# A change to a kernel

A Trainium2 kernel in raw Bass. Each change is traced through the code before it is run; then its result is given, and at the end why.

## The inputs

From the reference program:

~~~python
D_MODEL = 2048
BATCH = 1
SEQ = 128
DEPTH = 1
DEC_BATCH = 1
DEC_SEQ = 512
PAST_LEN = 128
GRID_W = 64
HEAD_DIM = 128
N_DIFF_HEADS = 8
DIFF_QK_DIM = HEAD_DIM // 2
N_GQA_HEADS = 8
N_GQA_KV_HEADS = 2
GQA_GROUP = N_GQA_HEADS // N_GQA_KV_HEADS
MIX_WIDTH = (N_DIFF_HEADS + N_GQA_HEADS) * HEAD_DIM
DIFF_QK_W = N_DIFF_HEADS * 2 * DIFF_QK_DIM
DIFF_V_W = N_DIFF_HEADS * HEAD_DIM
GQA_Q_W = N_GQA_HEADS * HEAD_DIM
GQA_KV_W = N_GQA_KV_HEADS * HEAD_DIM
IN_PROJ_W = 2 * DIFF_QK_W + DIFF_V_W + GQA_Q_W + 2 * GQA_KV_W
N_EXPERTS = 16
CAPACITY_FACTOR = 2
D_EXPERT = D_MODEL // 2
Q_BLOCK = 128
ROPE_THETA = 10000.0
NORM_EPS = 1e-6
N_MOD = 6
kernel_name = "hybrid_diff_gqa_ec_diffusion_step"
~~~

The reference program's inputs, by name, type and shape:

~~~text
x_prompt: float32 [1, 128, 2048]
x_sample: float32 [1, 512, 2048]
c: float32 [1, 2048]
cache_diff_k: float32 [1, 1, 128, 8, 2, 64]
cache_diff_v: float32 [1, 1, 128, 8, 128]
cache_gqa_k: float32 [1, 1, 128, 2, 128]
cache_gqa_v: float32 [1, 1, 128, 2, 128]
c_ctx: float32 [2048]
norm1_g: float32 [1, 2048]
norm2_g: float32 [1, 2048]
w_mod: float32 [1, 2048, 12288]
b_mod: float32 [1, 12288]
w_in: float32 [1, 2048, 4608]
w_out: float32 [1, 2048, 2048]
diff_lambda_q1: float32 [1, 64]
diff_lambda_k1: float32 [1, 64]
diff_lambda_q2: float32 [1, 64]
diff_lambda_k2: float32 [1, 64]
diff_subln_g: float32 [1, 128]
gqa_q_norm_g: float32 [1, 128]
gqa_k_norm_g: float32 [1, 128]
w_router: float32 [1, 2048, 16]
w_expert_gate: float32 [1, 16, 2048, 1024]
w_expert_up: float32 [1, 16, 2048, 1024]
w_expert_down: float32 [1, 16, 1024, 2048]
final_norm_g: float32 [2048]
~~~

## The kernel

This version passes the check below. Parts that the changes do not touch are left out, as marked.

~~~python
import math
from contextlib import ExitStack
import numpy as np
import concourse.bass as bass
from concourse import mybir
from concourse.alu_op_type import AluOpType as ALU
F32 = mybir.dt.float32
F32R = mybir.dt.float32r
BF16 = mybir.dt.bfloat16
U32 = mybir.dt.uint32
ACT = mybir.ActivationFunctionType
AX = mybir.AxisListType.X
P = 128
D = 2048
KC = D // P
LAT, CTX = 512, 128
TOK = LAT + CTX
NT = TOK // P
# ... lines 19 to 27 left out
NE = 16
DE = 1024
CL, CX = 2 * LAT // NE, 2 * CTX // NE
CAP = CL + CX
# ... lines 32 to 36 left out
HALF = 1024
# ... lines 38 to 45 left out
CXP = 32
# ... lines 47 to 51 left out
PARTS = [(0, 2), (2, 4), (6, 4), (10, 4), (14, 2)]
PART_CHUNKS = [2 * size for _, size in PARTS]
PART_AT = [sum(PART_CHUNKS[:i]) for i in range(len(PARTS) + 1)]
GROUPS = ["A0", "A1", "A2", "A3", "A4", 2, 3, 4]
N_MODA = 2 * KC
# ... lines 57 to 97 left out
    at, after = {}, []
# ... lines 99 to 114 left out
def make_steps():
    def mods(*ns):
        return [("mod", n) for n in ns]
    def first(*ks):
# ... lines 119 to 147 left out
    later, c = [], N_MODA
    for o, b in enumerate(ORDER):
        for k in range(12 if o == 0 else 0, KC):
# ... lines 151 to 155 left out
            later = [(i - 1, s) for i, s in later]
            steps += [s for i, s in later if i == 0]
            later = [x for x in later if x[0] > 0]
# ... lines 159 to 192 left out
    assert piece == N_HALF and c == N_PAIRED and not later
# ... lines 194 to 202 left out
XP = [s for s in STEPS if s[0] in ("cvec", "vectors", "bmod", "paired", "cache", "x", "rows", "cols")]
# ... lines 204 to 213 left out
def build(nc, a, laid, outs):
# ... lines 215 to 219 left out
    with ctx:
# ... lines 221 to 238 left out
        def rounded_views(stage, runs):
            views, at_word = {}, 0
            with ExitStack() as laid:
                for name, offset, count, words in sorted(runs, key=lambda r: r[1]):
                    if offset > at_word:
                        laid.enter_context(nc.sbuf_tensor(f"{stage}_below_{name}", [P, offset - at_word], F32R))
                    views[name] = [laid.enter_context(nc.sbuf_tensor(f"{stage}_{name}{i}", [P, words], F32R))
# ... lines 246 to 324 left out
        tok_row = at(W0 + 4608, LAT)[0:CL, :]
        spread = at(W0 + 4096, CL)
        picked = at(W0 + 4096 + CL, CX)
        xstage = at(H0 + 2064, KC, CAP)
        xL = at(H0 + 3344, KC, CL)
        xC = at(H0 + 4368, KC, CXP)
        sg = [at(W0 + NB, NB), at(W0 + 2 * NB, NB), at(W0 + 6400, NB)]
# ... lines 332 to 338 stand in the diff
        xrow_out = at(H0 + 4880, D)
        ctx_rows = at(H0 + 4880, 3 * NB)
        assert 4880 + D <= 6928 and L0 - SLOT == H0 + 8192
# ... lines 342 to 345 left out
        ident = sb("ident", [P, P])
# ... lines 347 to 352 left out
        modT = sb("modT", [P, 6, 2, KC])
# ... lines 354 to 373 left out
        r_picked = sb("r_picked", [CL, 1])
# ... lines 375 to 378 left out
        affT = at(E_LAST + NB, LAT // 2)[0:4 * NE, :]
        vals = at(W0 + LAT, CL)[0:4 * NE, :]
        idx = at(W0 + LAT + CL, CL)[0:4 * NE, :].bitcast(U32)
        idxf = at(W0 + LAT + 2 * CL, CL)[0:4 * NE, :]
        slots = at(W0 + LAT + 3 * CL, 2, 2, NE)[0:CL]
        later = at(W0 + LAT + 4 * CL, NE)[0:CL, :]
        moved = at(W0 + LAT + 4 * CL + NE, NE)[0:CL, :]
        flip = at(W0 + LAT + 5 * CL, CL)[0:CL, :]
        aff32 = at(W0 + 1024, TL, 2 * NE)
        assert LAT + 6 * CL <= 1024 and 2 * NE <= CL and 4 * NE == CL
        gateC = sb("gateC", [CAP, NE])
        idxC = sb("idxC", [CAP, NE + 1], U32)
        gcol = sb("gcol", [CAP, 1])
        tok_id = sb("tok_id", [P, 1])
        ssf = sb("ssf", [P, NT])
        ssr, rrow = ms2[0:CAP, 0:2], ms2[0:CAP, 2:3]
        rf = sb("rf", [P, NT])
        ps = ctx.enter_context(nc.psum_tensor("ps", [P, 8 * 512], F32))
        def bank(i, n=1):
            return ps[:, 512 * i:512 * (i + n)]
# ... lines 399 to 434 left out
        flip_ready = sem("flip_ready")
# ... lines 436 to 475 left out
        out_done = sem("out_done")
        out_taken = sem("out_taken")
# ... lines 478 to 488 left out
        route_ready = sem("route_ready")
        lexp_done = sem("lexp_done")
        route_turned = sem("route_turned")
        cols_ready = sem("cols_ready")
# ... lines 493 to 500 left out
        xC_ready = sem("xC_ready")
        t1_done = sem("t1_done")
# ... lines 503 to 563 left out
        def after_out(eng, i):
            if i % 8 == 7:
                eng.wait_ge(out_done, NT * (i // 8 + 1))
# ... lines 567 to 578 left out
            raw = at(OUT_AT[s] + i % 2 * HALF, HALF)
            return raw, parts_D["w_hi"][i % HI_D][:, :], parts_D[f"w_lo{s}"][0][:, i % 2 * HALF:(i % 2 + 1) * HALF]
        def three_products(eng, out, x_parts, w_parts, start, stop):
            (x_hi, x_lo), (w_hi, w_lo) = x_parts, w_parts
            eng.matmul(out, x_hi, w_hi, start=start, stop=False)
            eng.matmul(out, x_lo, w_hi, start=False, stop=False)
            return eng.matmul(out, x_hi, w_lo, start=False, stop=stop)
        def turned_piece(n, t):
            return x1[:, t, NB * n:NB * (n + 1)] if n < 3 else tail_T[t]
        def x_dram(t):
            return x_sample[0, P * t:P * (t + 1), :] if t < TL else x_prompt[0]
        def unit(u):
            t, j = SEQ[u]
            nc_, keys = (2 if j < DH else 1), (LAT + PAST if t < TL else 4 * CTX)
# ... lines 593 to 626 left out
        def S_both(u, keys):
            at0 = S_STEP - LAT - P if u == 0 else 0
# ... lines 629 to 634 left out
        def _(sp):
# ... lines 636 to 639 left out
            def mod_chunk(n):
                where, s, _ = mod_slot(n)
# ... lines 642 to 671 left out
            for cols, src in ((slice(DH * HD, VW), gv_d), (slice(0, NB), dv_d)):
                sp.dma_start(V[:, 0:TL, cols], src[0:LAT, :].rearrange("(t p) c -> p t c", p=P)).then_inc(v_in, 16)
                sp.dma_start(V[:, NT, cols], src[LAT:TOK, :]).then_inc(v_in, 16)
# ... lines 675 to 687 left out
            for c, us in ((13, (0,)), (14, (1,)), (15, (2, 3, 4, 5))):
                after_out(sp, 2 * c + 1)
                if c == 15:
                    sp.wait_ge(early_stored, 96)
                    sp.dma_start(ctx_rows, x1_d[LAT:TOK, 0:3 * NB]).then_inc(ctx_in, 16)
# ... lines 693 to 720 left out
        def _(pe):
# ... lines 722 to 725 left out
            def four_scored(u):
                _, _, comps, _, _, _ = unit(u)
# ... lines 728 to 734 left out
            def scores(u):
                t, j, comps, keys, kh, _ = unit(u)
# ... lines 737 to 757 left out
            for step in STEPS:
# ... lines 759 to 764 left out
                elif kind == "cvec":
                    pe.wait_ge(c_in, 32)
                    b = xp_bank(transposes_before(step))
                    pe.transpose(b[:, 0:32], vrows[:, :], ident[0:32, 0:32]).then_inc(xp_done, 1)
                elif kind == "vectors":
                    pe.wait_ge(small_in, 16 * N_SMALL)
                    b = xp_bank(transposes_before(step))
                    pe.transpose(b[:, 0:33], grows[:, :], ident[0:33, 0:33]).then_inc(xp_done, 1)
                elif kind == "bmod":
                    b = xp_bank(transposes_before(step))
                    pe.transpose(b[:, 0:96], brows[:, :], ident[0:96, 0:96]).then_inc(xp_done, 1)
# ... lines 776 to 789 left out
                elif kind == "cols":
                    pe.wait_ge(mod_copied, step[1] + 1)
                    b = xp_bank(transposes_before(step))
                    for g in range(PARTS[step[1]][1] if step[1] < len(PARTS) else 4):
                        cols = mstage[:, P * g:P * (g + 1)] if step[1] < len(PARTS) else by_pairs(mstage)[:, g // 2, g % 2, :]
                        mm = pe.transpose(b[:, P * g:P * (g + 1)], cols, ident[:, :])
                    mm.then_inc(xp_done, 1)
                elif kind == "x":
                    _, t, g = step
# ... lines 799 to 804 left out
                elif kind == "mod":
# ... lines 806 to 813 left out
                    if n < N_MODA and size == 4:
                        for r in range(2):
                            for c in range(4):
                                i, cols = 2 * r + c % 2, slice(NB // 2 * (1 - c // 2), NB // 2 * (2 - c // 2))
# ... lines 818 to 822 left out
                    for c in range(4):
                        x, w = cT[:, 2 * k + c % 2, :], quarter_views(n)[:, 2 * (c % 2) + 1 - c // 2, :]
                        mm = pe.matmul(bank(5)[32 * c:32 * (c + 1), :], x, w, start=(k == 0), stop=(k == size - 1),
                                       skip_group_check=True)
# ... lines 827 to 850 left out
                elif kind == "projk":
                    _, blk, k = step
                    o = ORDER.index(blk)
                    u = 8 * o + k // 2
                    _, w_hi, w_lo = half_b(u)
# ... lines 856 to 870 left out
                elif kind == "rows":
                    _, blk, t = step
# ... lines 873 to 880 left out
            def prob_transposes(u):
                t, j, comps, keys, _, _ = unit(u)
# ... lines 883 to 889 left out
                if keys > 4 * P:
# ... lines 891 to 893 left out
                    mm = pe.transpose(fifth_ps[:, 0:P], E[:, u % 2, 0, 4 * P:5 * P], ident[:, :])
                mm.then_inc(pt_done, 1)
            def values(u):
                t, j, comps, keys, kh, _ = unit(u)
# ... lines 898 to 902 left out
                if is_four(u):
                    for i, j in enumerate(four_heads(u)):
                        col = HD * key_head(j)
                        mm = pe.matmul(O_four[:, i, :], PT[:, u % 2, P * i:P * (i + 1)], V[:, NT, col:col + HD],
                                       start=True, stop=True, skip_group_check=True)
# ... lines 908 to 914 left out
            def out_transposes(t, r, b):
# ... lines 916 to 920 left out
                for h in range(4):
                    mm = pe.transpose(b[:, HD * h:HD * (h + 1)], orow_of(t)[:, 4 * r + h, :], ident[:, :])
# ... lines 923 to 945 left out
            def raw_transposes(n, t):
# ... lines 947 to 951 left out
                for c in range(4):
                    mm = pe.transpose(bank(5 + i % 2)[:, P * c:P * (c + 1)], rows[:, c // 2, c % 2, :], ident[:, :])
                mm.then_inc(rt_done, 1)
            def router(n, pair):
                tiles = [t for t in (2 * pair, 2 * pair + 1) if t < NT]
                pe.wait_ge(rt_taken, NT * n + tiles[-1] + 1)
                for r in range(2):
                    for g in range(2 * len(tiles)):
                        t, c = tiles[g // 2], 2 * r + g % 2
                        mm = pe.matmul(bank(7)[32 * g:32 * (g + 1), P * pair:P * (pair + 1)],
                                       wrm[:, 4 * n + c].rearrange("p v e -> p (v e)"),
                                       turned_piece(n, t)[:, P * c:P * (c + 1)], start=False, stop=(n == 3 and r == 1),
                                       skip_group_check=True)
                mm.then_inc(logits_done, len(tiles))
            for i in range(32):
                n, h = i // 8, i % 8
                _, w_hi, w_lo = half_d(i)
# ... lines 969 to 973 left out
                for t, j in turns:
# ... lines 975 to 977 left out
                    if e == 0 and n > 0:
                        pe.wait_ge(out_taken, NT * (n - 1) + t + 1)
# ... lines 980 to 982 left out
                    if e == HEADS - 1:
                        mm.then_inc(out_done, 1)
# ... lines 985 to 990 left out
                if i in LATE_SUM_AT:
# ... lines 992 to 994 left out
                    for v in range(2):
                        for c in range(4):
                            mm = pe.matmul(bank(7)[32 * c:32 * (c + 1), 3 * P:4 * P], row_sum(4 * v + q),
                                           late_acc[:, v, P * c:P * (c + 1)], start=(q == 0 and v == 0),
                                           stop=(q == 3 and v == 1), skip_group_check=True)
                    mm.then_inc(late_summed, 1)
                if i == 3:
                    pe.wait_ge(wr_in, 16)
                    for k in range(KC):
                        mm = pe.matmul(bank(5)[0:2, 0:NE], modT[:, 3, :, k], wr[:, k, :], start=(k == 0), stop=(k == KC - 1))
# ... lines 1005 to 1023 left out
            router(3, 2)
            pe.wait_ge(out_taken, 4 * NT)
            pe.wait_ge(cst_taken, 3)
            for t in range(NT):
# ... lines 1028 to 1034 stand in the diff
                mm = pe.matmul(bank(1)[half, P * (t % 2):P * (t % 2 + 1)], aff32[:, t, :], ident[:, :], start=True, stop=True,
                               skip_group_check=True)
            mm.then_inc(route_turned, 1)
            pe.wait_ge(rstd2_ready, 2)
            pe.wait_ge(rt_taken, 4 * NT)
            for t in range(NT):
                to = bank(6)[:, P * t:P * (t + 1)] if t < TL else bank(3)[:, 2 * P:3 * P]
# ... lines 1042 to 1049 stand in the diff
            for n, what in ((0, idxf), (1, vals)):
                pe.matmul(bank(7)[CL:CAP, 4 * P - 2 * NE + NE * n:4 * P - 2 * NE + NE * (n + 1)], what[:, 0:CX], ctx, start=True,
                          stop=True, skip_group_check=True)
            pe.matmul(bank(7)[0:CX, 4 * P - 3 * NE:4 * P - 2 * NE], idxf[:, 0:CX], ctx, start=True, stop=True,
                      skip_group_check=True).then_inc(route_turned, 1)
            for _ in range(6):
                pe.matmul(bank(0)[:, 0:P], ident[:, :], ident[:, :], start=True, stop=True, skip_group_check=True)
            pe.wait_ge(ctx_in, 16)
            pe.wait_ge(route_ready, 4)
            left, right = by_pairs(ctx_rows), by_pairs(x1[:, TL, 3 * NB:D])
# ... lines 1060 to 1066 stand in the diff
                    for half, rows in ((1, high), (0, low)):
                        mm = pe.matmul(bank(3)[0:CL, NE * (2 * half + n):NE * (2 * half + n + 1)], what, rows, start=True,
                                       stop=True, skip_group_check=True)
                mm.then_inc(route_turned, 1)
                pe.wait_ge(route_ready, 6)
                pe.wait_ge(flip_ready, 1)
# ... lines 1073 to 1080 stand in the diff
            def gathered_transposes(only):
                for g, (k0, n, b) in enumerate(FIRST):
                    if g not in only:
                        continue
                    pe.wait_ge(gathered, 16)
                    pe.wait_ge(spread_ready, 1)
                    for k in range(k0, k0 + n):
                        mm = pe.matmul(bank(b)[:, CL * (k - k0):CL * (k - k0 + 1)], xs_cols[:, k // 2, k % 2, :],
                                       spread[0:CL, :], start=True, stop=True, skip_group_check=True)
                    mm.then_inc(t1_done, 1)
            def landed(e, u):
                pe.wait_ge(xlanded[u % RING_U], e * (16 * (XCH // RING_E)) + 16 * (u // RING_U + 1))
            def token_round(g, e_rows, j, r, start, stop):
                w = halves(j + 1, r) + halves(j, r)
                for q in range(4):
                    mm = pe.matmul(bank(g)[32 * q:32 * q + 32, :], e_rows, w[q], start=start, stop=stop, skip_group_check=True)
# ... lines 1097 to 1107 left out
            def context_pair(i):
                for r in range(2):
                    k = 2 * i + r
                    mm = token_round(2, xC[:, k, :], 2 * i, r, k == 0, k == KC - 1)
                return mm
            def context_ahead(i):
                landed(0, i)
                pe.wait_ge(xC_ready, 2 * i + 2)
                context_pair(i)
            def down_round(b, qs, w_four, f):
                for q, g in enumerate(qs):
                    mm = pe.matmul(bank(b)[32 * q:32 * q + 32, :], hT[g][:, f, :], w_four[q], start=f == 0, stop=f == 7,
                                   skip_group_check=True)
# ... lines 1121 to 1128 left out
            def expert(e, first):
                for i in range(6):
                    if first and i in (0, 1, 3):
                        pe.wait_ge(xsT_ready, (0, 1, 1, 2)[i] + 1)
                    elif i == 0:
                        pe.wait_ge(xsT_ready, e * 3 + 3)
                    last = latent_pair(e, i, (0, 1))
                    if not first or i >= CTX_AHEAD:
                        last = context_pair(i)
# ... lines 1138 to 1143 stand in the diff
                if first:
                    pe.wait_ge(xC_ready, KC)
                context_pair(6).then_inc(xused, 2)
# ... lines 1147 to 1161 left out
                for f in range(3, 8):
                    if f % 2 == 0:
                        landed(e, 8 + f // 2)
                    mm = context_down(f)
                    if f == 7:
# ... lines 1167 to 1181 stand in the diff
                expert(e, False)
        @block.scalar
        def _(act):
# ... lines 1185 to 1212 left out
            def exps(u):
                t, j, comps, keys, _, scale = unit(u)
# ... lines 1215 to 1220 left out
                for c in range(comps):
                    ins = act.activation(E[:, u % 2, c, 0:keys], S_ps(u, c, keys), ACT.Exp,
                                         bias=nmax[:, u % 4, c:c + 1], scale=scale,
                                         accum_out=ssum[:, u % 4, c:c + 1])
                ins.then_inc(exp_done, 1)
            for step in STEPS:
# ... lines 1227 to 1239 left out
                elif kind == "x" and step[2] % 2 == 0:
                    _, t, g = step
# ... lines 1242 to 1245 left out
                elif kind == "modcopy":
                    mi = step[1]
                    act.wait_ge(mod_done, mi + 1 + mi // (len(GROUPS) - 1))
                    if mi > 0 and GROUPS[mi - 1] != 2:
                        act.wait_ge(xp_done, transposes_before(("cols", mi - 1)) + 1)
# ... lines 1251 to 1254 left out
                elif kind == "split":
                    u = step[1]
                    raw, w_hi, _ = half_b(u)
# ... lines 1258 to 1261 left out
                elif kind == "xsplit":
                    k = step[1]
                    if k in [k0 for k0, _ in PARTS]:
                        act.wait_ge(A1_ready, [k0 for k0, _ in PARTS].index(k) + 1)
                    for v, cols in ((0, slice(0, LAT)), (1, slice(LAT, TOK))):
                        ins = act.activation(parts_B["x_hi"][k][:, cols], xT[:, k, cols], ACT.Identity,
                                             bias=modT[:, 0, v, k:k + 1], scale=A1[:, v, k:k + 1])
# ... lines 1269 to 1271 left out
                elif kind == "rows":
                    _, blk, t = step
# ... lines 1274 to 1284 left out
                    else:
                        col = P * t if t < TL else LAT + PAST
# ... lines 1287 to 1290 left out
                elif kind == "cache":
# ... lines 1292 to 1294 left out
                    act.activation(kT[:, h0:h0 + n, LAT:LAT + PAST], b[:, 0:n * HD].rearrange("p (h t) -> p h t", h=n),
# ... lines 1296 to 1317 left out
            def high_out(i):
                raw, w_hi, _ = half_d(i)
# ... lines 1320 to 1326 left out
            for u in range(UNITS):
# ... lines 1328 to 1337 left out
                ins = act.activation(PT[:, u % 2, 0:min(keys, LAT)], four_ps[:, 0:min(keys, LAT)], ACT.Copy)
                if keys > LAT:
                    ins = act.activation(PT[:, u % 2, LAT:keys], fifth_ps[:, 0:keys - LAT], ACT.Copy)
# ... lines 1341 to 1380 left out
            def store_rows(n):
                cols = slice(NB * n, NB * (n + 1))
                for dst in (x1_d, acc_d):
                    act.dma_start(dst[:, cols].rearrange("(t p) n -> p t n", p=P), x1[:, :, cols]).then_inc(early_stored, 16)
# ... lines 1385 to 1394 left out
                        take_raw(NT * (n - 1) + t)
            for t in range(NT):
                squares(3, (t,))
# ... lines 1398 to 1409 stand in the diff
            act.dma_start(fgB, final_g.partition_broadcast(P)).then_inc(fg_in, 16)
            act.wait_ge(x_placed, NT)
            act.dma_start(G2[0:CL, :], mod_d[1, 0].partition_broadcast(CL)).then_inc(g2_in, 16)
            act.dma_start(G2[CL:CAP, :], mod_d[1, 1].partition_broadcast(CX)).then_inc(g2_in, 16)
# ... lines 1414 to 1419 left out
            for e in range(NE):
# ... lines 1421 to 1432 left out
                for n in range(2):
                    act.activation(xrow_out[CL:CAP, NB * n:NB * (n + 1)], bank(6)[CXP * n:CXP * n + CX, :], ACT.Copy)
# ... lines 1435 to 1437 left out
            for h in range(2):
                act.wait_ge(rows_ready, NE + h)
                act.wait_ge(f_squared, NT + h)
                act.activation(junkF[0:CAP, 0:2 * NB], xrow_out[0:CAP, 2 * NB * h:2 * NB * (h + 1)], ACT.Square,
                               accum_out=ssr[:, h:h + 1]).then_inc(f_squared, 1)
        @block.gpsimd
        def _(pool):
            def rows16(v):
                return v.rearrange("o (k p) -> (o k) p", p=P)
            pool.memset(ident[:, :], 0.0).then_inc(ident_half, 1)
            pool.wait_ge(ident_half, 1)
            pool.affine_select(out=ident[:, :], in_=ident[:, :], compare_op=ALU.not_equal, fill=1.0, base=0,
# ... lines 1450 to 1469 left out
            def mod_chunk(n):
                where, s, _ = mod_slot(n)
# ... lines 1472 to 1482 left out
            def half_load(j):
# ... lines 1484 to 1488 left out
                cols = slice(GROUPS[-1] * D + HALF * hf, GROUPS[-1] * D + HALF * (hf + 1))
                pool.dma_start(half_piece(j), w_mod_v[k, :, cols]).then_inc(piece_landed[j % 3], 16)
# ... lines 1491 to 1555 left out
            for t in range(NT):
                cols = slice(NB * 3, D)
                pool.wait_ge(x1_done, NT * 3 + t + 1)
                for dst, stored in ((x1_d, raw_stored), (acc_d, acc_stored)):
                    pool.dma_start(dst[P * t:P * (t + 1), cols], x1[:, t, cols]).then_inc(stored, 16)
# ... lines 1561 to 1564 left out
            pool.wait_ge(route_ready, 2)
            pool.memset(flip, 0.0).then_inc(ident_half, 1)
            pool.wait_ge(ident_half, 2)
            pool.affine_select(out=flip, in_=flip, compare_op=ALU.not_equal, fill=1.0, base=1 - CL,
                               pattern=[[1, CL]], channel_multiplier=1).then_inc(flip_ready, 1)
            pool.iota(tok_row, [[1, LAT]], base=0, channel_multiplier=0, allow_small_or_imprecise_dtypes=True)\
                .then_inc(flip_ready, 1)
            pool.wait_ge(out_done, 4 * NT)
            pool.wait_ge(raw_stored, N_STORED)
            pool.wait_ge(early_stored, 96)
            pool.wait_ge(cols_ready, 1)
            pool.sem_inc(row_free, 1)
            pool.indirect_dma_start(xs[0:CL, :], None, x1_d[:, :],
                                    bass.IndirectOffsetOnAxis(ap=idxC[0:CL, 0:1], axis=0)).then_inc(gathered, 16)
# ... lines 1579 to 1585 stand in the diff
                pool.wait_ge(rows_ready, e + 1)
                pool.indirect_dma_start(acc_d[:, :], bass.IndirectOffsetOnAxis(ap=idxC[:, e:e + 1], axis=0),
# ... lines 1588 to 1594 stand in the diff
                pool.wait_ge(fms_ready, t + 1)
                power(rf[:, t:t + 1], ssf[:, t:t + 1], 1, frstd_ready)
            pool.wait_ge(fms_ready, NT + 1)
            pool.tensor_tensor(rrow, ssr[:, 0:1], mhalf[0:CAP, 0:1], ALU.pow).then_inc(frstd_ready, 1)
            pool.wait_ge(rows_ready, NE + 2)
            pool.wait_ge(y_out, 16 * TL)
            pool.indirect_dma_start(y_sample[0], bass.IndirectOffsetOnAxis(ap=idxC[0:CL, NE - 1:NE], axis=0),
                                    xrow_out[0:CL, :], None).then_inc(scattered, 16)
            pool.wait_ge(c_out, 16)
            pool.indirect_dma_start(y_prompt[0], bass.IndirectOffsetOnAxis(ap=idxC[0:CX, NE:NE + 1], axis=0),
                                    xrow_out[CL:CAP, :], None).then_inc(scattered, 16)
        @block.vector
        def _(dve):
            steps = [0]
            def link(ins):
                steps[0] += 1
                ins.then_inc(dve_step, 1)
                dve.wait_ge(dve_step, steps[0])
# ... lines 1613 to 1621 left out
            def mean_squares(b):
                W, h = (KVH * HD, KVH) if b == 8 else (NB, NB // HD)
                for t in range(NT):
# ... lines 1625 to 1629 left out
                    ins = dve.tensor_reduce(ssg[:, t, 0:h], rz[:, 0:W].rearrange("p (h d) -> p h d", h=h), AX, ALU.add)
# ... lines 1631 to 1707 left out
            def maxima(u):
                t, j, comps, keys, _, scale = unit(u)
# ... lines 1710 to 1712 left out
                if is_four(u):
                    link(dve.tensor_reduce(four_stats(u)[0], four_scores(u), AX, ALU.max))
                    return
                S = S_both(u, keys) if comps == 2 else S_ps(u, 0, keys).rearrange("p (c k) -> p c k", c=1)
                link(dve.tensor_reduce(mx[:, 0:comps], S, AX, ALU.max))
# ... lines 1718 to 1722 left out
            def four_combine(u):
                probs = four_probs(u)
                _, total, inverse, factor = four_stats(u)
                dve.wait_ge(exp_done, u + 1)
                dve.wait_ge(probs_ready, u)
                link(dve.tensor_reduce(total, probs, AX, ALU.add))
# ... lines 1729 to 1736 left out
            def combine(u):
                t, j, comps, keys, _, _ = unit(u)
# ... lines 1739 to 1752 left out
            for step in STEPS:
# ... lines 1754 to 1779 left out
                elif kind == "x" and step[2] % 2 == 1:
                    _, t, g = step
# ... lines 1782 to 1804 left out
                elif kind == "lam":
                    link(dve.tensor_tensor(lamv[:, 0], lamv[:, 0], lamv[:, 1], ALU.mult))
                    dve.tensor_reduce(lams[:, :], lamv[:, 0], AX, ALU.add).then_inc(lam_sum, 1)
# ... lines 1808 to 1810 left out
                elif kind == "cols":
# ... lines 1812 to 1833 left out
                    for v in range(2):
                        dst, bias = modT[:, m, v, :], bmodT[:, KC * m:KC * (m + 1)]
# ... lines 1836 to 1853 left out
                elif kind == "xsplit":
                    k = step[1]
                    if k in [k0 for k0, _ in PARTS]:
                        dve.wait_ge(A1_ready, [k0 for k0, _ in PARTS].index(k) + 1)
# ... lines 1858 to 1925 left out
            def residual(n):
                for t in range(NT):
# ... lines 1928 to 1930 left out
                    dve.wait_ge(out_done, i + 1)
                    v = 0 if t < TL else 1
                    cols = slice(NB * n, NB * (n + 1))
                    if i > 0:
                        dve.wait_ge(x1_done, i)
                    dve.tensor_tensor(gtmp, bank(t), G1[:, v, cols], ALU.mult).then_inc(out_taken, 1)
                    dve.wait_ge(out_taken, i + 1)
                    dve.tensor_tensor(x1[:, t, cols], x1[:, t, cols], gtmp, ALU.add).then_inc(x1_done, 1)
# ... lines 1939 to 1955 left out
            for i in range(32):
# ... lines 1957 to 1963 left out
                if i == 30:
                    link(dve.memset(aff32[:, :, :], -1.0))
                    for m, (a0, v) in enumerate(((0, 0), (2 * NE * 2, 0), (0, 1))):
                        sel = ident[:, a0:a0 + 4 * NE].rearrange("p (c v e) -> p v e c", c=2, v=2)[:, v]
                        ins = dve.tensor_reduce(by_kind[:, m, :], sel, AX, ALU.add)
# ... lines 1969 to 1978 left out
                if i == 3:
                    dve.wait_ge(cst_done, 1)
                    dve.memset(ones[:, :], 1.0)
                    for v in range(2):
                        ins = dve.tensor_scalar(cst2[:, NE * v:NE * (v + 1)], bank(5)[0:2, 0:NE], ident[0:2, v:v + 1], None,
# ... lines 1984 to 1988 left out
                for _ in range(LATE_AT.get(i, 0)):
                    late_piece(late)
                    late += 1
            dve.wait_ge(out_done, 4 * NT)
            dve.memset(xC[:, :, :], 0.0).then_inc(xC_zero, 1)
            dve.wait_ge(x1_squared, 4 * NT)
            link(dve.tensor_reduce(ms2[:, :], ss2[:, :, :], AX, ALU.add))
# ... lines 1996 to 2006 left out
            link(dve.tensor_reduce(lmax[:, :], logit[:, :, :], AX, ALU.max))
            dve.tensor_tensor(logit[:, :, :], logit[:, :, :], bc(lmax[:, :], NE, 2), ALU.subtract).then_inc(route_ready, 1)
            dve.wait_ge(lexp_done, 1)
            link(dve.tensor_reduce(lmax[:, :], aff[:, :, :], AX, ALU.add))
# ... lines 2011 to 2014 left out
            ins.then_inc(route_ready, 1)
            dve.wait_ge(route_turned, 1)
            row = bank(1)[0:4 * NE, 0:LAT // 2]
            for r in range(CL // 8):
# ... lines 2019 to 2021 left out
                if r == CX // 8 - 1:
                    dve.tensor_copy(idxf[:, 0:CX], idx[:, 0:CX]).then_inc(route_ready, 1)
                if r == CX // 8:
                    dve.wait_ge(route_turned, 3)
                    dve.wait_ge(const_ready, 2)
                    dve.tensor_scalar(picked, bank(5)[:, 0:CX], tok_id[:, 0:1], rstd2[:, TL:TL + 1], ALU.is_equal, ALU.mult)\
                        .then_inc(route_ready, 1)
# ... lines 2029 to 2031 left out
            dve.tensor_copy(idxf[:, CX:CL], idx[:, CX:CL]).then_inc(route_ready, 1)
            dve.wait_ge(route_turned, 5)
            dve.tensor_copy(slots.rearrange("p h n e -> p (h n e)"), bank(3)[0:CL, 0:4 * NE]).then_inc(route_ready, 1)
            dve.wait_ge(route_ready, 6)
            dve.wait_ge(route_turned, 6)
            turned = bank(4)[0:CL, 0:2 * NE]
            dve.scalar_tensor_tensor(out=later, in0=turned[:, 0:NE], scalar=float(LAT // 2), in1=slots[:, 0, 0, :],
                                     op0=ALU.add, op1=ALU.subtract)
            link(dve.tensor_tensor(moved, turned[:, NE:2 * NE], slots[:, 0, 1, :], ALU.is_gt))
# ... lines 2041 to 2067 stand in the diff
                src = bank(b)[:, 0:n * CL].rearrange("p (k c) -> p k c", k=n)
                return dve.tensor_tensor(xstage[:, k0:k0 + n, lat], src, bc(A2[:, 0, k0:k0 + n], CL, 2), ALU.mult)
            def shifted_latents(ks):
                return dve.tensor_tensor(xL[:, ks, :], xstage[:, ks, lat], bc(modT[:, 3, 0, ks], CL, 2), ALU.add)
            def shifted(ks):
                shifted_latents(ks)
                return dve.tensor_tensor(xC[:, ks, 0:CX], xstage[:, ks, con], bc(modT[:, 3, 1, ks], CX, 2), ALU.add)
# ... lines 2075 to 2092 left out
            def gather_columns(e):
                for c in range(0, CAP, 8):
                    _, places = nc.values_load_multi_w_load_instructions(
                        bass.at_runtime_partition(offs[0:1, c:c + 8], e + 1), engines=[mybir.EngineType.DVE], min_val=0,
# ... lines 2097 to 2102 left out
            def expert_turn(e):
# ... lines 2104 to 2108 left out
                for n in range(2, 4):
                    ins = dve.tensor_copy(xrow_out[CL:CAP, NB * n:NB * (n + 1)], bank(6)[CXP * n:CXP * n + CX, :])
# ... lines 2111 to 2113 left out
                for h, taken, at_least in ((0, half_taken, e + 1), (1, y_taken, e + 2)):
                    cs = slice(2 * NB * h, 2 * NB * (h + 1))
                    dve.wait_ge(taken, at_least)
                    ins = dve.scalar_tensor_tensor(out=xrow_out[0:CAP, cs], in0=xrow_out[0:CAP, cs], scalar=gcol[:, 0:1],
                                                   in1=G2[0:CAP, cs], op0=ALU.mult, op1=ALU.mult)
# ... lines 2119 to 2125 stand in the diff
                    dve.wait_ge(t1_scaled, 1)
                else:
                    link(ins)
# ... lines 2129 to 2134 stand in the diff
                x_k = x1[:, t, :].rearrange("p (k c) -> p k c", k=KC)
                r_t = bank(6)[:, P * t:P * (t + 1)] if t < TL else bank(3)[:, 2 * P:3 * P]
                dve.tensor_tensor(x_k, x_k, bc(r_t, KC), ALU.mult).then_inc(x_normed, 1)
            dve.wait_ge(g2_in, 32)
            dve.wait_ge(x_normed, NT)
            dve.wait_ge(route_ready, 5)
# ... lines 2141 to 2145 left out
            def final_scale(t, cols=slice(0, D)):
                dve.wait_ge(frstd_ready, t + 1)
                return dve.scalar_tensor_tensor(out=finals[t][:, cols], in0=finals[t][:, cols], scalar=rf[:, t:t + 1],
                                                in1=fgB[:, cols], op0=ALU.mult, op1=ALU.mult)
# ... lines 2150 to 2158 left out
            for n in range(2, 4):
                ins = dve.tensor_copy(xrow_out[CL:CAP, NB * n:NB * (n + 1)], bank(6)[CXP * n:CXP * n + CX, :])
# ... lines 2161 to 2166 left out
            for h, taken, at_least in ((0, half_taken, NE), (1, y_taken, NE + 1)):
                cs = slice(2 * NB * h, 2 * NB * (h + 1))
                dve.wait_ge(taken, at_least)
                link(dve.scalar_tensor_tensor(out=xrow_out[0:CAP, cs], in0=xrow_out[0:CAP, cs], scalar=gcol[:, 0:1],
                                              in1=G2[0:CAP, cs], op0=ALU.mult, op1=ALU.mult))
                dve.tensor_tensor(xrow_out[0:CAP, cs], xrow_out[0:CAP, cs], xs[0:CAP, cs], ALU.add).then_inc(rows_ready, 1)
# ... lines 2173 to 2177 left out
            for h in range(2):
                cs = slice(2 * NB * h, 2 * NB * (h + 1))
                ins = dve.scalar_tensor_tensor(out=xrow_out[0:CAP, cs], in0=xrow_out[0:CAP, cs], scalar=rrow,
                                               in1=fgB[0:CAP, cs], op0=ALU.mult, op1=ALU.mult)
            ins.then_inc(rows_ready, 1)
def rope_tables():
    t = np.arange(LAT)
    row, col = (t // GRID_W).astype(np.float32), (t % GRID_W).astype(np.float32)
    cols = []
    for dim in (DQ, HD):
# ... lines 2188 to 2191 left out
        both = np.stack([ang, ang], axis=2)
        cols += [np.cos(both).reshape(LAT, dim), (np.sin(both) * sign).reshape(LAT, dim)]
    return np.concatenate(cols, axis=1).astype(np.float32)
# ... lines 2195 to 2202 left out
def by_blocks(w):
    rows, cols = np.asarray(w).shape[1:]
    v = np.asarray(w)[0].reshape(rows // (4 * P), 4, P, cols // NB, NB)
    return np.ascontiguousarray(v.transpose(3, 0, 2, 1, 4)).reshape(rows // (4 * P) * (cols // NB), P, 4, NB)
def by_units(gate, up, down):
    first = [np.asarray(w)[0].reshape(NE, KC // 2, P, 1, 2 * DE) for w in (gate, up)]
    last = np.asarray(down)[0].reshape(NE, DE // P // 2, 2, P, D).transpose(0, 1, 3, 2, 4)
    return np.ascontiguousarray(np.concatenate([np.concatenate(first, axis=3), last], axis=1)).reshape(NE, -1, P, 2 * D)
# ... lines 2211 to 2214 left out
_OUTS = [(1, CTX, D), (1, LAT, D), (1, 1, CTX, DH, 2, DQ), (1, 1, CTX, DH, HD), (1, 1, CTX, KVH, HD),
# ... lines 2216 to 2237 left out
~~~

## The check

Each version is built for the chip and then run in the instruction-level simulator with its race detector on. The run must end, and the outputs must be finite and agree with the reference within bounds. A version can fail by a data race, a semaphore race, a deadlock, NaN or inf, wrong values, a read of memory that it has not written, or a refusal by the build. The simulator fills memory that was never written with NaN and refuses most reads of bytes that still belong to an earlier tile. The race detector takes semaphore waits and drains, with what follows from them, as order. Queue order serves between TensorE's matmuls and transposes, except in the row-tile case below; on another engine it does not order a compute instruction's write after an earlier compute instruction's read, whatever the distance. It also counts as data races, when nothing orders them, two engines on one PSUM bank and 32-partition quadrant, reads included; two matmuls from different row tiles of one tiling mode into one bank and quadrant; and two Pool instructions in which different Q7 cores both read or both write the same 16 partitions, the cores being counted from each operand's start partition. A wait on an engine's compute instruction covers its earlier compute instructions. Most reads of SBUF or PSUM bytes last written under another tensor's name are refused, padding included.

## Change 1, to the kernel above

~~~diff
--- before.py
+++ after.py
@@ -332,7 +332,7 @@
         hid = [at(W0 + 3 * NB, DE // 4), at(W0 + 3 * NB + DE // 4, DE // 4), at(W0 + 6144, DE // 4)]
         assert W0 + 6400 + NB <= E_LAST
         FIRST = [(0, 2, 3), (2, 4, 7), (6, 6, 4), (12, 4, 5)]
-        CTX_AHEAD = 6
+        LISTS_AFTER, CTX_AHEAD = 1, 5
         hT = [at(H0 + 6928 + DE // 4 * g, 8, 32) for g in range(3)]
         row_of, tile_of, off_of = [at(H0 + 7696 + NE * i, NE)[0:CAP, :] for i in range(3)]
         offs = at(H0 + 7744, CAP)[0:NE, :].bitcast(U32)
@@ -1028,7 +1028,8 @@
                 mm = pe.matmul(bank(0)[:, NE * t:NE * (t + 1)], logits_T[:, P * (t // 2):P * (t // 2 + 1)],
                                by_kind[:, 2 if t == TL else t % 2, :], start=True, stop=True, skip_group_check=True)
             mm.then_inc(cst_done, 1)
-            pe.wait_ge(out_taken, 4 * NT)
+            for _ in range(10):
+                pe.matmul(bank(4)[:, 0:P], ident[:, :], ident[:, :], start=True, stop=True, skip_group_check=True)
             pe.wait_ge(route_ready, 2)
             for t in range(TL):
                 half = slice(2 * NE * (t // 2), 2 * NE * (t // 2 + 1))
@@ -1042,8 +1043,6 @@
                 mm = pe.matmul(to, r_rows[:, t, :], ident[:, :], start=True, stop=True, skip_group_check=True)
             mm.then_inc(route_turned, 1)
             low, high, ctx = (ident[0:4 * NE, NE * g:NE * (g + 1)] for g in (0, 2, 1))
-            for _ in range(14):
-                pe.matmul(bank(0)[:, 0:P], ident[:, :], ident[:, :], start=True, stop=True, skip_group_check=True)
             pe.wait_ge(route_ready, 3)
             pe.matmul(bank(5)[:, 0:CX], ctx[:, 0:1].broadcast_to([4 * NE, P]), idxf[:, 0:CX], start=True, stop=True,
                       skip_group_check=True).then_inc(route_turned, 1)
@@ -1060,7 +1059,8 @@
             for k in range(KC):
                 cols = left[:, k // 2, k % 2, :] if k < 12 else right[:, (k - 12) // 2, k % 2, :]
                 mm = pe.matmul(bank(0)[:, CX * k:CX * (k + 1)], cols, picked, start=True, stop=True, skip_group_check=True)
-            mm.then_inc(t1_done, 1)
+                if k in (3, KC - 1):
+                    mm.then_inc(t1_done, 1)
             def latent_lists():
                 pe.wait_ge(route_ready, 5)
                 for n, what in ((0, idxf), (1, vals)):
@@ -1073,8 +1073,7 @@
                 pe.matmul(bank(4)[0:CL, 0:2 * NE], flip, slots[:, 1].rearrange("p n e -> p (n e)"), start=True, stop=True,
                           skip_group_check=True).then_inc(route_turned, 1)
             def column_places():
-                pe.wait_ge(cols_ready, 2)
-                pe.wait_ge(cols_ready, 3)
+                pe.wait_ge(cols_ready, 4)
                 pe.matmul(bank(7)[0:NE, 3 * P:3 * P + CAP], off_of[:, :], ident[0:CAP, 0:CAP], start=True, stop=True,
                           skip_group_check=True).then_inc(route_turned, 1)
             xs_cols = by_pairs(xs[0:CL, 0:D])
@@ -1138,6 +1137,8 @@
                     last.then_inc(xused, 2)
                     if first and i < 2:
                         gathered_transposes((2 + i,))
+                    if first and i == 2:
+                        column_places()
                 for g in range(2):
                     latent_pair(e, 6, (g,))
                     latent_pair(e, 7, (g,)).then_inc(lat_done, 1)
@@ -1167,15 +1168,11 @@
                         mm.then_inc(con_out, 1)
                     latent_down(f, 0)
                     latent_down(f, 1).then_inc(xused, 1)
-            context_ahead(0)
-            context_ahead(1)
+            for i in range(LISTS_AFTER):
+                context_ahead(i)
             latent_lists()
-            context_ahead(2)
-            context_ahead(3)
-            column_places()
-            for i in range(4, CTX_AHEAD):
+            for i in range(LISTS_AFTER, CTX_AHEAD):
                 context_ahead(i)
-            pe.wait_ge(route_ready, 7)
             gathered_transposes((0, 1))
             expert(0, True)
             with pe.Fori(1, NE) as e:
@@ -1398,12 +1395,13 @@
                 take_raw(3 * NT + t)
             act.wait_ge(route_ready, 1)
             act.activation(aff[:, :, :], logit[:, :, :], ACT.Exp).then_inc(lexp_done, 1)
-            act.wait_ge(t1_done, 1)
             act.wait_ge(xC_zero, 1)
             for k in range(KC):
+                if k in (0, 4):
+                    act.wait_ge(t1_done, 1 if k == 0 else 2)
                 act.activation(xC[:, k, 0:CX], bank(0)[:, CX * k:CX * (k + 1)], ACT.Identity, bias=modT[:, 3, 1, k:k + 1],
                                scale=A2[:, 1, k:k + 1]).then_inc(xC_ready, 1)
-            act.wait_ge(cols_ready, 4)
+            act.wait_ge(cols_ready, 2)
             act.activation(spread[0:CL, :], ident[0:CL, 0:CL], ACT.Copy, scale=r_picked[:, 0:1]).then_inc(spread_ready, 1)
             act.wait_ge(route_turned, 2)
             act.wait_ge(g2_stored, 64)
@@ -1579,7 +1577,7 @@
             pool.wait_ge(acc_stored, N_STORED)
             pool.wait_ge(rt_taken, 4 * NT)
             pool.wait_ge(x1_squared, 4 * NT)
-            pool.wait_ge(t1_done, 1)
+            pool.wait_ge(t1_done, 2)
             for t in range(NT):
                 pool.tensor_copy(x1[:, t, 3 * NB:D], tail_T[t]).then_inc(x_placed, 1)
             for e in range(NE - 1):
@@ -1588,7 +1586,7 @@
                                         xrow_out[0:CAP, :], None, compute_op=ALU.add).then_inc(scattered, 16)
                 pool.wait_ge(scattered, 16 * (e + 1))
                 pool.sem_inc(row_free, 1)
-            pool.wait_ge(t1_done, len(FIRST) + 1)
+            pool.wait_ge(t1_done, len(FIRST) + 2)
             pool.indirect_dma_start(xs[0:CAP, 0:D], None, acc_d[:, :],
                                     bass.IndirectOffsetOnAxis(ap=idxC[:, NE - 1:NE], axis=0)).then_inc(gathered, 16)
             for t in range(NT):
@@ -2041,27 +2039,16 @@
             link(dve.tensor_tensor(later, later, moved, ALU.mult))
             link(dve.tensor_tensor(later, later, slots[:, 0, 0, :], ALU.add))
             dve.tensor_copy(idxC[0:CL, 0:NE], later).then_inc(cols_ready, 1)
+            dve.wait_ge(route_turned, 2)
+            dve.wait_ge(flip_ready, 2)
+            link(dve.scalar_tensor_tensor(out=tok_row, in0=tok_row, scalar=later[0:CL, 0:1], in1=bank(6)[0:CL, 0:LAT],
+                                          op0=ALU.is_equal, op1=ALU.mult))
+            dve.tensor_reduce(r_picked[:, :], tok_row, AX, ALU.add).then_inc(cols_ready, 1)
             ctx_lists = bank(7)[:, 4 * P - 3 * NE:4 * P]
             dve.tensor_scalar(idxC[CL:CAP, 0:NE], ctx_lists[CL:CAP, NE:2 * NE], float(LAT - P), None, ALU.add)
             dve.tensor_copy(gateC[CL:CAP, :], ctx_lists[CL:CAP, 2 * NE:3 * NE])
             dve.tensor_scalar(idxC[0:CX, NE:NE + 1], ctx_lists[0:CX, NE - 1:NE], -float(P), None, ALU.add)
             dve.tensor_tensor(gateC[0:CL, :], turned[:, NE:2 * NE], slots[:, 0, 1, :], ALU.max).then_inc(cols_ready, 1)
-            dve.wait_ge(cols_ready, 2)
-            dve.wait_ge(out_done, 4 * NT)
-            link(dve.tensor_copy(row_of[:, :], idxC[:, 0:NE]))
-            link(dve.tensor_scalar(tile_of[:, :], row_of[:, :], float(P), None, ALU.is_ge))
-            for t in range(2, NT):
-                link(dve.scalar_tensor_tensor(out=tile_of[:, :], in0=row_of[:, :], scalar=float(P * t), in1=tile_of[:, :],
-                                              op0=ALU.is_ge, op1=ALU.add))
-            dve.scalar_tensor_tensor(out=off_of[:, :], in0=tile_of[:, :], scalar=float(D - P), in1=row_of[:, :],
-                                     op0=ALU.mult, op1=ALU.add).then_inc(cols_ready, 1)
-            dve.wait_ge(route_turned, 2)
-            dve.wait_ge(flip_ready, 2)
-            link(dve.scalar_tensor_tensor(out=tok_row, in0=tok_row, scalar=row_of[0:CL, 0:1], in1=bank(6)[0:CL, 0:LAT],
-                                          op0=ALU.is_equal, op1=ALU.mult))
-            dve.tensor_reduce(r_picked[:, :], tok_row, AX, ALU.add).then_inc(cols_ready, 1)
-            dve.wait_ge(route_turned, 7)
-            dve.tensor_copy(offs[:, :], bank(7)[0:NE, 3 * P:3 * P + CAP]).then_inc(route_ready, 1)
             lat, con = slice(0, CL), slice(CL, CAP)
             kinds = ((0, lat), (1, con))
             def scaled(k0, n, b):
@@ -2119,7 +2106,7 @@
                 ins.then_inc(rows_ready, 1)
             dve.sem_inc(con_taken, 1)
             for g, (k0, n, b) in enumerate(FIRST):
-                dve.wait_ge(t1_done, g + 2)
+                dve.wait_ge(t1_done, g + 3)
                 ins = scaled(k0, n, b)
                 if g == len(FIRST) - 1:
                     ins.then_inc(t1_scaled, 1)
@@ -2129,6 +2116,17 @@
                 ins = shifted_latents(slice(k0, k0 + n))
                 if g != 2:
                     ins.then_inc(xsT_ready, 1)
+            dve.wait_ge(cols_ready, 3)
+            dve.wait_ge(out_done, 4 * NT)
+            link(dve.tensor_copy(row_of[:, :], idxC[:, 0:NE]))
+            link(dve.tensor_scalar(tile_of[:, :], row_of[:, :], float(P), None, ALU.is_ge))
+            for t in range(2, NT):
+                link(dve.scalar_tensor_tensor(out=tile_of[:, :], in0=row_of[:, :], scalar=float(P * t), in1=tile_of[:, :],
+                                              op0=ALU.is_ge, op1=ALU.add))
+            dve.scalar_tensor_tensor(out=off_of[:, :], in0=tile_of[:, :], scalar=float(D - P), in1=row_of[:, :],
+                                     op0=ALU.mult, op1=ALU.add).then_inc(cols_ready, 1)
+            dve.wait_ge(route_turned, 7)
+            dve.tensor_copy(offs[:, :], bank(7)[0:NE, 3 * P:3 * P + CAP]).then_inc(route_ready, 1)
             dve.wait_ge(x_placed, NT)
             dve.wait_ge(route_turned, 2)
             for t in (TL, *range(TL)):
~~~

### Trace

1. The diff, hunk by hunk.
- `CTX_AHEAD` becomes 5, and `LISTS_AFTER = 1` is new.
- PE, routing: the second `out_taken` wait goes. Ten filler matmuls enter bank 4, and fourteen fillers in bank 0 go.
- PE, context pick: `t1_done` is raised at k = 3 and k = 15, not once.
- `column_places` waits for `cols_ready` 4. It moves into `expert(0, True)` after i == 2.
- PE: `latent_lists` comes after one context pair. `pe.wait_ge(route_ready, 7)` goes.
- ACT: xC chunks 0 to 3 wait for `t1_done` 1, and the others for 2. `spread` waits for `cols_ready` 2.
- Pool: the `t1_done` thresholds rise by one.
- DVE: `tok_row`/`r_picked` moves ahead of the context lists and uses `later`. The `row_of`/`tile_of`/`off_of` work and the `offs` copy move behind the FIRST loop. That loop waits for g + 3.

2. Bank 4 fillers: can they meet a DVE read? `residual` reads `bank(t)`, t up to 4, and increments `out_taken`. After `router(3, 2)` the code still has `pe.wait_ge(out_taken, 4 * NT)`, so the removed line was a duplicate and the residual reads are over. The operand `ident` is 128 x 128 on all rows, as in the existing fillers. The output is 128 fp32 columns, inside one bank. The next printed use of bank 4 is `flip`, also on PE. Nothing printed opposes the fillers.

3. `t1_done` count. Context picks give 1 (k = 3) and 2 (k = 15). Gathered groups 0 to 3 give 3, 4, 5, 6. DVE waits g + 3 = 3, 4, 5, 6. Pool waits 2 and later `len(FIRST) + 2` = 6. All increments are PE's, in matmul order. The numbers agree.

4. What happens in bank 0 between the two increments? CX = 2 * 128 / 16 = 16. The PE loop writes `bank(0)[:, CX * k:CX * (k + 1)]`:
- k = 0: columns 0 to 15.
- k = 3: columns 48 to 63, then `t1_done` = 1.
- k = 4: columns 64 to 79.
- k = 15: columns 240 to 255, then `t1_done` = 2.
All 256 columns lie in the one 512-column bank 0, on all four quadrants.

5. ACT side. At k = 0 it executes `act.wait_ge(t1_done, 1 if k == 0 else 2)`, so 1. It then reads `bank(0)[:, 0:16]`, and for k = 1, 2, 3 columns 16 to 63. Only k = 4 waits for 2. Are the reads of k = 0 to 3 ordered against PE's writes of k = 4 to 15? ACT's other waits are `route_ready` 1, from DVE before the picks, and `xC_zero`, incremented by DVE just after `out_done` 4 * NT. Neither follows PE's k = 4. In the other direction, PE's k = 4 to 15 have no wait inside the loop, so they do not wait for `xC_ready`.
The bytes are disjoint, but bank and quadrants are equal. The Trainium skill's PSUM page says a TensorE write and a ScalarE read of the same bank and quadrant collide even at disjoint columns, and that guarding must be by bank and quadrant. The old code's single increment after k = 15 gave that guard. PE issues twelve more matmuls directly behind the one that releases ACT, so the overlap is real as well as unordered.

6. The removed `route_ready` 7 wait: what did it cover? DVE incremented to 7 after the `offs` copy, so PE's `gathered_transposes((0, 1))` was behind all DVE list reads. Now group 0 (bank 3) and group 1, `(2, 4, 7)`, wait only for `gathered` 16 and `spread_ready` 1. `gathered` depends on `cols_ready` 1, and `spread_ready` on `cols_ready` 2. DVE raises 2 at the `r_picked` reduce, and only afterwards reads `ctx_lists`, `bank(7)[..., 464:512]`, three times on partitions 64 to 79 and 0 to 15, then raises 3.
Group 1 writes `bank(7)[:, 0:256]` on all partitions. No printed wait between puts it after `cols_ready` 3: `context_ahead(1)` to `(4)` wait for `landed` and `xC_ready` up to 10, which ACT supplies before `spread`. This is a second unordered pair on one bank, again with disjoint bytes. Bank 3 itself: the `slots` copy precedes `route_ready` 6, which PE waits for in `latent_lists`, so that read is finished.

7. Bank 4 for `gateC`: `turned` is read before `cols_ready` 3. Group 2 writes bank 4 in expert 0 at i == 0, after `xsT_ready` 1. DVE issues that increment behind the `gateC` op, and a wait on an engine's compute instruction covers its earlier compute instructions. That read is ordered.

8. Can the moved `column_places` hang? PE does i = 0 (group 2, `t1_done` 5), i = 1 (group 3, `t1_done` 6), i = 2, then waits for `cols_ready` 4. DVE reaches `off_of` after the FIRST loop, whose last wait is 6, already given. It also waits `out_done` 4 * NT, long met. The printed `xsT_ready` wait at i = 1 needs 2, from group 1 (`g != 2` excludes only group 2), at `t1_done` 4. No cycle. `route_turned` runs 1 aff32, 2 r_rows, 3 broadcast, 4 context lists, 5 latent lists, 6 flip, 7 column places, matching DVE's 7. `column_places` writes bank 7 columns 384 to 463 after DVE has scaled group 1, by `cols_ready` 4.

9. The moved `tok_row` op: `later` lies at W0 + 768 with 16 words, written under that name by a linked op. The scalar is `later[0:CL, 0:1]`, fp32, 64 partitions. Bank 6 holds four 128-column r_rows pieces, covered by `route_turned` 2, and `flip_ready` 2 covers the iota. `later` is a whole token index, so it equals what `row_of` would hold. Only one tensor input is PSUM. This is legal, and the values are unchanged.

10. `cols_ready` 1, 2, 3, 4 all come from DVE, so no threshold is ambiguous. Pool's gather waits for 1 and reads only `idxC[0:CL, 0:1]`. The scatters at `idxC[:, e]` wait for `rows_ready`, after DVE has filled the context part.

11. Weighing. Values, counts and progress look sound. Two bank conflicts stand: ACT reads of bank 0 for k = 0 to 3 against PE writes for k = 4 to 15, met first, and DVE's `ctx_lists` reads of bank 7 against gathered group 1. The forecast is a data race report, first on bank 0.

Verdict before the run: it fails with a data race (chance of passing: 4 in 100).

### Result

The version failed with a data race.

~~~text
PsumBankConflict: PSUM bank conflict (core 0): Activation READ(ps) and the earlier PE WRITE(ps) both use PSUM bank 0, partitions 0-31, and nothing orders them: the earlier instruction is PE instruction #4842 and engine Activation is only synchronized with PE instructions through #4832.
Prior Instruction I-6228 :  PE Matmult out=[dt.float32@ps_set+208:[[4096, 128], [1, 16]]] in=[dt.float32@arena_set+46656:[[51584, 128], [1, 16]], dt.float32@arena_set+30209:[[51584, 128], [2, 128]]] start_tensor_calc=True stop_tensor_calc=True tile_size=(128, 128) tile_position=(0, 0) 
Current Instruction I-8368 : ACT Activation wait:S[t1_done]>=1 out=[dt.float32@arena_set+4368:[[51584, 128], [1, 16]]] in=[dt.float32@ps_set:[[4096, 128], [1, 16]], dt.float32@modT_set+112:[[192, 128], [1, 1]], dt.float32@A2_set+16:[[32, 128], [1, 1]], 0] func=ActivationFunctionType.Identity  update:S[xC_ready]++1
~~~

## Trying a fix

Step 5 found this: the ACT read at `ps_set`, k = 0, meets the PE write at +208, k = 13; #4832 is k = 3 and #4842 is k = 13. Early chunks need their own bank; bank 5 is free after `route_ready` 4. Step 6's bank 7 pair needs `cols_ready` 3.

~~~diff
--- before.py
+++ after.py
@@ -1059,5 +1059,6 @@
             for k in range(KC):
                 cols = left[:, k // 2, k % 2, :] if k < 12 else right[:, (k - 12) // 2, k % 2, :]
-                mm = pe.matmul(bank(0)[:, CX * k:CX * (k + 1)], cols, picked, start=True, stop=True, skip_group_check=True)
+                mm = pe.matmul(bank(5 if k < 4 else 0)[:, CX * k:CX * (k + 1)], cols, picked, start=True, stop=True,
+                               skip_group_check=True)
                 if k in (3, KC - 1):
                     mm.then_inc(t1_done, 1)
@@ -1145,4 +1146,5 @@
                 if first:
                     pe.wait_ge(xC_ready, KC)
+                    pe.wait_ge(route_ready, 7)
                 context_pair(6).then_inc(xused, 2)
                 context_pair(7).then_inc(xused, 2)
@@ -1174,4 +1176,5 @@
             for i in range(LISTS_AFTER, CTX_AHEAD):
                 context_ahead(i)
+            pe.wait_ge(cols_ready, 3)
             gathered_transposes((0, 1))
             expert(0, True)
@@ -1400,5 +1403,5 @@
                 if k in (0, 4):
                     act.wait_ge(t1_done, 1 if k == 0 else 2)
-                act.activation(xC[:, k, 0:CX], bank(0)[:, CX * k:CX * (k + 1)], ACT.Identity, bias=modT[:, 3, 1, k:k + 1],
+                act.activation(xC[:, k, 0:CX], bank(5 if k < 4 else 0)[:, CX * k:CX * (k + 1)], ACT.Identity, bias=modT[:, 3, 1, k:k + 1],
                                scale=A2[:, 1, k:k + 1]).then_inc(xC_ready, 1)
             act.wait_ge(cols_ready, 2)
~~~

Chunks 0 to 3 go through bank 5, whose DVE reader ends before `route_ready` 4; its next printed writer, group 3, follows `spread_ready`, behind the ACT reads. Bank 0 is read only after `t1_done` 2. The `cols_ready` 3 wait guards bank 7; `route_ready` 7 keeps later bank 7 writes behind the `offs` copy, and `column_places` precedes it, so no cycle forms. Left-out users of the banks or moved scratch remain the main risk; passing is likely. Chance of passing: 80 in 100.

The patched version passed the check.

The run confirms that the patched version passes, but it was not run on a chip. The bank 0 fault is cured, with the early start of ACT kept. The `cols_ready` 3 wait closes step 6's pair, though no run tested it alone. The `route_ready` 7 wait, likewise untested alone, is partly a guess: no later writer of bank 7 is printed. It gives up some of PE's freedom to run ahead of the `offs` copy.

## Why change 1 failed

The deciding rule is to guard PSUM by bank and quadrant, not by address. It is on the PSUM page of the Trainium skill and in the check. Before the change, the single `t1_done` increment after k = 15 kept every ACT read of these picks behind the last PE write.

A chip could be harmed: that page says that a TensorE write and a ScalarE read that overlap in time in one bank and quadrant raise an error, with status 1004, and that the colliding reader mostly gets wrong data.

The trace in hindsight. Step 5 decided it.

The runs neither confirm nor refute the second doubt, step 6: the failing run reported only the bank 0 pair, and the patched version already carries a wait for the other. The code supports the doubt: DVE reads `ctx_lists` in bank 7 after raising `cols_ready` to 2, while group 1 of `gathered_transposes` could write bank 7 from there. In the patched version, `pe.wait_ge(cols_ready, 3)` stands before groups 0 and 1, and that count comes after those reads.

Steps 7 and 8 rest partly on left-out lines around the `FIRST` loop and in `expert`.

To carry over. When one semaphore increment for a batch of matmuls into a single PSUM bank is split so a reader can start early, check that the remaining writes go to another bank or quadrant, or that a wait orders them against the early reads; disjoint columns do not separate them. When a late wait such as `route_ready` 7 is removed, list every access by another engine that it had covered, and find what else orders each one.
